# A change to a kernel

A Trainium2 kernel in Tile for eight cores. Each change is traced through the code before it is run; then its result is given, and at the end why.

## The inputs

From the reference program:

~~~python
D_MODEL = 1024
BATCH = 1
SEQ = 2048
DEPTH = 1
HEAD_DIM = 64
FOX_HEADS = 8
DIFF_HEADS = 4
FOX_WIDTH = FOX_HEADS * HEAD_DIM
DIFF_WIDTH = DIFF_HEADS * 2 * HEAD_DIM
MIX_WIDTH = FOX_WIDTH + DIFF_WIDTH
IN_WIDTH = 3 * FOX_WIDTH + FOX_HEADS + 3 * DIFF_WIDTH
D_FF = ((8 * D_MODEL // 3 + 255) // 256) * 256
BLOCK_Q = 128
EPS = 1e-6
kernel_name = "fox_diffattn_hybrid_adaln"
_drawn_inputs = setup_float32
def setup_float32(seed: int = 0) -> dict:
    key = jax.random.key(0)
    ks = jax.random.split(key, 20)
    f32 = jnp.float32
    nrm = lambda k, shape, s: jax.random.normal(k, shape, f32) * s
    d = D_MODEL
    return {
        "x": nrm(ks[0], (BATCH, SEQ, d), 1.0),
        "c": nrm(ks[1], (BATCH, d), 1.0),
        "ln1_g": 1.0 + nrm(ks[2], (DEPTH, d), 0.02),
        "ln2_g": 1.0 + nrm(ks[3], (DEPTH, d), 0.02),
        "w_ada": nrm(ks[4], (DEPTH, d, 6 * d), 0.5 * d ** -0.5),
        "b_ada": nrm(ks[5], (DEPTH, 6 * d), 0.02),
        "w_in": nrm(ks[6], (DEPTH, d, IN_WIDTH), d ** -0.5),
        "b_f": 1.5 + nrm(ks[7], (DEPTH, FOX_HEADS), 0.1),
        "fox_qk_g": 1.0 + nrm(ks[8], (DEPTH, 2, HEAD_DIM), 0.02),
        "diff_qk_g": 1.0 + nrm(ks[9], (DEPTH, 2, HEAD_DIM), 0.02),
        "diff_lam": nrm(ks[10], (DEPTH, 4, HEAD_DIM), 0.1),
        "diff_norm_g": 1.0 + nrm(ks[11], (DEPTH, 2 * HEAD_DIM), 0.02),
        "w_out": nrm(ks[12], (DEPTH, MIX_WIDTH, d), MIX_WIDTH ** -0.5),
        "w_gate": nrm(ks[13], (DEPTH, d, D_FF), d ** -0.5),
        "w_up": nrm(ks[14], (DEPTH, d, D_FF), d ** -0.5),
        "w_down": nrm(ks[15], (DEPTH, D_FF, d), D_FF ** -0.5),
    }
def setup_float32(seed=0):
    import zlib
    import numpy as np
    out = dict(_drawn_inputs(seed))
    spreads = {}
    factors = {'ln1_g': 8.0,
     'ln2_g': 8.0,
     'b_f': 8.0,
     'fox_qk_g': 8.0,
     'diff_qk_g': 8.0,
     'diff_lam': 3.723,
     'diff_norm_g': 26.131}
    for name, (base, spread) in spreads.items():
        noise = np.random.default_rng([zlib.crc32(name.encode()), seed]).standard_normal(out[name].shape)
        drawn = base * np.exp(spread * noise) if base else spread * noise
        out[name] = __import__('jax').numpy.asarray(drawn.astype(out[name].dtype))
    for name, factor in factors.items():
        out[name] = (out[name] * factor).astype(out[name].dtype)
    return out
def setup_inputs():
    return {k: jnp.asarray(v).astype(jnp.bfloat16) for k, v in setup_float32(0).items()}
~~~

## The kernel

This version passes the check below.

~~~python
import numpy as np
import concourse.bass as bass
import concourse.tile as tile
from concourse import mybir
AF = mybir.ActivationFunctionType
ALU = mybir.AluOpType
AX = mybir.AxisListType
BF = mybir.dt.bfloat16
FH = mybir.dt.float16
F32 = mybir.dt.float32
PSUM = bass.MemoryType.PSUM
ALL = [list(range(8))]
D = 1024
S = 2048
NF = 22
EPS = 1e-6
SC = 64.0
NEG = -1.0e30
def input_shard_spec():
    return {}
def kernel(tc, ins, outs):
    nc = tc.nc
    out = outs[0]
    pid = nc.sync.partition_id()
    slopes = np.array([2.0 ** (-2.0 * (r // 2 + 1)) for r in range(8)])
    pidx = np.arange(128)
    tab = np.zeros((8, 128, 18), np.float32)
    for r in range(8):
        for t in range(16):
            tab[r, :, t] = slopes[r] / SC * (128 * t + pidx)
        tab[r, :, 16] = 1.0 if r % 2 == 0 else 0.0
        tab[r, :, 17] = 0.0 if r % 2 == 0 else 1.0
    tabd = nc.inline_tensor(tab, name="percore")
    cst = np.zeros((128, 4, 128), np.float32)
    cst[:, 0] = np.eye(128)
    cst[:, 1] = pidx[:, None] <= pidx[None, :]
    cst[:, 2] = np.where(pidx[:, None] <= pidx[None, :], 0.0, NEG)
    cst[:, 3] = np.where(pidx[None, :] <= pidx[:, None], 0.0, NEG)
    cstd = nc.inline_tensor(cst, name="consts")
    with (
        tc.tile_pool(name="perm", bufs=1) as perm,
        tc.tile_pool(name="psum", bufs=1, space=PSUM) as pp,
        tc.tile_pool(name="dram", bufs=1, space=bass.MemoryType.DRAM) as dram,
    ):
        csf = perm.tile([128, 2, 128], F32, name="csf")
        idf = csf[:, 0, :]
        trif = csf[:, 1, :]
        idb = perm.tile([128, 128], BF, name="idb")
        idh = perm.tile([128, 128], FH, name="idh")
        onesf = perm.tile([128, 128], F32, name="onesf")
        onesb = perm.tile([128, 128], BF, name="onesb")
        pc = perm.tile([128, 18], F32, name="pc")
        nc.vector.memset(onesf[:], 1.0)
        nc.vector.memset(onesb[:], 1.0)
        gate = perm.tile([128, 8, 2816], BF, name="gate")
        wout = perm.tile([128, 8, D], BF, name="wout", tag="wo")
        recv = [perm.tile([128, 8, 192], BF, name=f"recv{g}") for g in range(2)]
        xown = perm.tile([128, 2, D], BF, name="xown")
        x2 = perm.tile([128, 2, D], F32, name="x2")
        g1b = perm.tile([128, D], BF, name="g1b")
        g2b = perm.tile([128, D], BF, name="g2b")
        mod48 = perm.tile([128, 48], F32, name="mod48")
        r16 = perm.tile([128, 16], F32, name="r16")
        a1 = perm.tile([128, 8], F32, name="a1")
        a2 = perm.tile([128, 8], F32, name="a2")
        vecT = perm.tile([128, 65], F32, name="vecT")
        small = perm.tile([128, 64], F32, name="small")
        modrow = perm.tile([4, 128], F32, name="modrow")
        modrow2 = perm.tile([4, 128], F32, name="modrow2")
        gdn = perm.tile([128, 1], F32, name="gdn")
        mhalf = perm.tile([128, 1], F32, name="mhalf")
        nc.vector.memset(mhalf[:], -0.5)
        epsc = perm.tile([128, 1], F32, name="epsc")
        nc.vector.memset(epsc[:], EPS)
        def rstd_ln(dst, ssq, n):
            nc.scalar.activation(dst, ssq, AF.Ln, bias=epsc[:], scale=1.0 / n)
            nc.scalar.activation(dst, dst, AF.Exp, scale=-0.5)
        def rstd_of(dst, ssq, n):
            nc.gpsimd.tensor_scalar(dst, ssq, 1.0 / n, EPS, ALU.mult, ALU.add)
            nc.gpsimd.tensor_tensor(dst, dst, mhalf[:, 0:1].to_broadcast(list(dst.shape)) if len(dst.shape) == 2 else mhalf[:, 0:1].unsqueeze(2).to_broadcast(list(dst.shape)), ALU.pow)
        nc.scalar.preload_act_table_set("natural_log_exp_and_others")
        attp = tc.tile_pool(name="attp", bufs=1)
        att = attp.__enter__()
        earlyp = tc.tile_pool(name="early", bufs=1, side="right")
        early = earlyp.__enter__()
        x0 = ins["x"][0]
        vecc = early.tile([8, 128], BF, name="vecc")
        vec = early.tile([128, 128], BF, name="vec")
        modrecv = early.tile([4, 8, 128], F32, name="modrecv", tag="u", bufs=2)
        modrecv2 = att.tile([4, 8, 128], F32, name="modrecv2")
        cmask = att.tile([128, 512], BF, name="cmask")
        maskT = att.tile([128, 128], BF, name="maskT")
        nc.scalar.dma_start(csf[:], cstd[:, 0:2, :])
        nc.scalar.dma_start(vecc[:], ins["c"][0].rearrange("(a b) -> a b", b=128))
        wada = early.tile([128, 8, 256], BF, name="wada", tag="xT2")
        wsrc = ins["w_ada"][0].rearrange("(k p) n -> p k n", p=128)
        nc.sync.dma_start(wada[:], wsrc[:, :, bass.ds(pid * 256, 256)])
        xst = early.tile([128, 2, D], BF, name="xst", tag="xT1")
        nc.sync.dma_start(xst[:], x0[bass.ds(pid * 256, 256), :].rearrange("(q p) d -> p q d", p=128))
        nc.scalar.dma_start(vec[0:8, :], ins["ln1_g"][0].rearrange("(a b) -> a b", b=128))
        nc.scalar.dma_start(vec[16:64, :], ins["b_ada"][0].rearrange("(a b) -> a b", b=128))
        nc.scalar.dma_start(vec[8:16, :], ins["ln2_g"][0].rearrange("(a b) -> a b", b=128))
        nc.scalar.dma_start(vec[64:65, :], ins["diff_norm_g"][0].unsqueeze(0))
        xn = []
        def loadx(t):
            xt = early.tile([128, D], BF, name=f"xn{t}", tag="xn", bufs=5)
            nc.sync.dma_start(xt[:], x0[128 * t:128 * t + 128, :])
            xn.append(xt)
        for t in range(4):
            loadx(t)
        wraw = early.tile([128, 8, 449], BF, name="wraw")
        w0 = ins["w_in"][0].rearrange("(k p) n -> p k n", p=128)
        for dst, n, off in ((0, 64, pid * 64), (64, 64, pid * 64 + 512), (128, 64, pid * 64 + 1544),
                            (192, 64, pid * 64 + 2056), (256, 1, pid + 1536), (257, 64, pid * 64 + 1024),
                            (321, 128, (pid // 2) * 128 + 2568)):
            nc.sync.dma_start(wraw[:, :, dst:dst + n], w0[:, :, bass.ds(off, n)], allow_slow_non_contiguous=True)
        bfb = early.tile([128, 1], BF, name="bfb")
        nc.sync.dma_start(bfb[:], ins["b_f"][:, bass.ds(pid, 1)].to_broadcast([128, 1]), allow_slow_non_contiguous=True)
        nc.sync.dma_start(pc[:], tabd[bass.ds(pid, 1), :, :].rearrange("a p c -> (a p) c"))
        gqt = early.tile([4, 64], BF, name="gqt")
        nc.sync.dma_start(gqt[0:2, :], ins["fox_qk_g"][0])
        nc.sync.dma_start(gqt[2:4, :], ins["diff_qk_g"][0])
        lamb = early.tile([128, 4, 64], BF, name="lamb")
        nc.sync.dma_start(lamb[:], ins["diff_lam"][:].to_broadcast([128, 4, 64]))
        csl = early.tile([128, 2, 128], F32, name="csl")
        nc.sync.dma_start(csl[:], cstd[:, 2:4, :])
        wadb = early.tile([128, 8, 512], BF, name="wadb", tag="xT3")
        for t in range(4, 16):
            loadx(t)
            if t == 7:
                nc.sync.dma_start(wadb[:], wsrc[:, :, bass.ds(pid * 512 + 2048, 512)])
        nc.vector.tensor_copy(idb[:], idf)
        nc.vector.tensor_copy(idh[:], idf)
        xv = x0.rearrange("(g a s p) d -> g a s p d", g=2, a=8, s=8)
        for g in range(2):
            nc.sync.dma_start(
                xown[:, g, :],
                xv[g][:, bass.ds(pid, 1), :, :].rearrange("a s p d -> a (s p) d"),
            )
        nc.sync.dma_start(wout[:], ins["w_out"][0].rearrange("(k p) n -> p k n", p=128))
        gsrc = ins["w_gate"][0].rearrange("(k p) n -> p k n", p=128)
        for k in range(8):
            nc.sync.dma_start(gate[:, k, :], gsrc[:, k, :])
        xT = {}
        def xtrans(t):
            c, q = divmod(t, 4)
            if q == 0:
                xT[c] = early.tile([128, 8, 512], BF, name=f"xT{c}", tag=f"xT{c}")
            ps = pp.tile([128, 8, 128], BF, name="psx", tag=("s1", "s2")[t % 2], bufs=2)
            for k in range(8):
                nc.tensor.transpose(ps[:, k, :], xn[t][:, 128 * k:128 * k + 128], idb[:])
            if t >= 4 or t % 2 == 1:
                nc.scalar.copy(xT[c][:, :, 128 * q:128 * q + 128], ps[:])
            else:
                nc.vector.tensor_copy(xT[c][:, :, 128 * q:128 * q + 128], ps[:])
        psc = pp.tile([128, 8], BF, name="psc", tag="tp")
        nc.tensor.transpose(psc[:], vecc[:], idb[0:8, 0:8])
        cT = small[:, 24:32]
        nc.vector.tensor_copy(cT, psc[:])
        nc.vector.tensor_scalar(small[:, 0:8], cT, -1.0, 80.0, ALU.mult, ALU.min)
        nc.scalar.activation(small[:, 0:8], small[:, 0:8], AF.Exp)
        nc.vector.tensor_scalar(small[:, 0:8], small[:, 0:8], 1.0, None, ALU.add)
        nc.vector.reciprocal(small[:, 8:16], small[:, 0:8])
        condh = perm.tile([128, 8], FH, name="condh")
        nc.vector.tensor_tensor(condh[:], cT, small[:, 8:16], ALU.mult)
        for t in range(4):
            xtrans(t)
        psm = pp.tile([128, 8], F32, name="psm", tag="u")
        for j in range(2):
            for k in range(8):
                nc.tensor.matmul(psm[:, j:j + 1], wada[:, k, 128 * j:128 * j + 128], condh[:, k:k + 1],
                                 start=(k == 0), stop=(k == 7))
        junk = early.tile([128, 2, D], BF, name="junk", tag="wp")
        ss = small[:, 16:18]
        nc.vector.tensor_tensor_reduce(junk[:, 0, :], xst[:, 0, :], xst[:, 0, :], 1.0, 0.0, ALU.mult, ALU.add, ss[:, 0:1])
        nc.scalar.activation(junk[:, 1, :], xst[:, 1, :], AF.Square, accum_out=ss[:, 1:2])
        pay = perm.tile([128, 4], F32, name="pay")
        rstd_ln(pay[:, 2:4], ss, D)
        nc.vector.tensor_copy(pay[:, 0:2], psm[:, 0:2])
        psr = pp.tile([4, 128], F32, name="psr", tag="tp")
        nc.tensor.transpose(psr[:], pay[:], idf)
        nc.vector.tensor_copy(modrow[:], psr[:])
        with tc.collective(replica_groups=ALL, shared_outs=[modrecv[:]], sems=1) as cc:
            inc = cc.remote_dma_broadcast_einops(modrecv[:], modrow[:], remote_sem=cc.sems[0], repeat="R p f -> S p R f")
            cc.wait_inc(cc.sems[0], inc, acquire=[modrecv[:]])
        psv = pp.tile([128, 80], BF, name="psv", tag="tp")
        nc.tensor.transpose(psv[:, 0:65], vec[0:65, :], idb[0:65, 0:65])
        nc.vector.tensor_copy(vecT[:], psv[:, 0:65])
        psb = pp.tile([128, 8, 4], F32, name="psb", tag="tp")
        for r in range(8):
            nc.tensor.transpose(psb[:, r, :], modrecv[:, r, :], csf[0:4, 0, 0:4])
        nc.vector.tensor_tensor(mod48[:, 0:16].rearrange("p (r j) -> p r j", j=2), psb[:, :, 0:2],
                                vecT[:, 16:32].rearrange("p (r j) -> p r j", j=2), ALU.add)
        nc.vector.tensor_copy(r16[:].rearrange("p (r j) -> p r j", j=2), psb[:, :, 2:4])
        nc.vector.scalar_tensor_tensor(a1[:], mod48[:, 8:16], 1.0, vecT[:, 0:8], ALU.add, ALU.mult)
        wp = early.tile([128, 8, 449], FH, name="wp", tag="wp")
        for k in range(8):
            nc.vector.tensor_scalar(wp[:, k, :], wraw[:, k, :], a1[:, k:k + 1], None, ALU.mult)
        shb = early.tile([128, 8, 128], FH, name="shb")
        nc.vector.tensor_copy(shb[:], mod48[:, 0:8].unsqueeze(2).to_broadcast([128, 8, 128]))
        bbc = early.tile([128, 449], F32, name="bbc")
        def bias():
            psbias = pp.tile([128, 449], F32, name="psbias", tag="tp")
            for k in range(8):
                nc.tensor.matmul(psbias[:], shb[:, k, :], wraw[:, k, :], start=(k == 0), stop=(k == 7))
            nc.vector.tensor_copy(bbc[:], psbias[:])
            nc.vector.tensor_tensor(bbc[:, 256:257], bbc[:, 256:257], bfb[:], ALU.add)
        psg = pp.tile([64, 4], BF, name="psg", tag="tp")
        nc.tensor.transpose(psg[:], gqt[:], idb[0:4, 0:4])
        gk = perm.tile([128, 2], F32, name="gk")
        gt4 = perm.tile([64, 4], F32, name="gt4")
        nc.vector.tensor_copy(gt4[:], psg[:])
        nc.vector.memset(gk[:], 1.0)
        for i in range(2):
            nc.vector.scalar_tensor_tensor(gk[0:64, i:i + 1], gt4[:, 2 * i:2 * i + 1], 0.125,
                                           gt4[:, 2 * i + 1:2 * i + 2], ALU.mult, ALU.mult)
        lprod = early.tile([128, 2, 64], F32, name="lprod")
        lsum = early.tile([128, 2], F32, name="lsum")
        sj = perm.tile([128, 1], F32, name="sj")
        lv = lamb[:].rearrange("p (a b) f -> p a b f", b=2)
        nc.vector.tensor_tensor(lprod[:], lv[:, :, 0, :], lv[:, :, 1, :], ALU.mult)
        nc.vector.tensor_reduce(lsum[:], lprod[:], axis=AX.X, op=ALU.add)
        nc.scalar.activation(lsum[:], lsum[:], AF.Exp)
        nc.vector.tensor_tensor(sj[:], lsum[:, 1:2], lsum[:, 0:1], ALU.subtract)
        nc.vector.tensor_scalar(sj[:], sj[:], -0.2, None, ALU.add)
        nc.vector.scalar_tensor_tensor(sj[:], sj[:], pc[:, 17:18], pc[:, 16:17], ALU.mult, ALU.add)
        nc.vector.memset(cmask[:, 0:384], 0.0)
        nc.vector.tensor_copy(cmask[:, 384:512], csl[:, 1, :])
        nc.vector.tensor_copy(maskT[:], csl[:, 0, :])
        V = att.tile([128, 16, 194], BF, name="V")
        nc.gpsimd.memset(V[:, :, 0:1], 1.0)
        nc.gpsimd.memset(V[:, :, 193:194], 1.0)
        stg = [early.tile([128, 4, 4, 128], FH, name=f"stg{i}") for i in range(2)]
        mst = [att.tile([128, 4, 128], FH, name=f"mst{i}") for i in range(2)]
        for i in range(2):
            nc.gpsimd.memset(stg[i][:, :, :, 64:128], 0.0)
            nc.gpsimd.memset(stg[i][:, :, 0, 64:66], SC)
            nc.gpsimd.memset(stg[i][:, :, 2, 64:65], SC)
            nc.gpsimd.memset(stg[i][:, :, 1, 96:97], SC)
            nc.gpsimd.memset(stg[i][:, :, 3, 96:97], SC)
            nc.gpsimd.memset(mst[i][:], 0.0)
        Q, K = [], []
        for c in range(4):
            Q.append(att.tile([128, 2, 512], FH, name=f"Q{c}"))
            K.append(att.tile([128, 2, 512], FH, name=f"K{c}"))
        carry = att.tile([128, 5], F32, name="carry")
        nc.vector.memset(carry[:, 0:1], 0.0)
        def inproj(c):
            u = early.tile([128, 4, 257], F32, name="u", tag="u", bufs=2)
            ssq = early.tile([128, 4, 4], F32, name="ssq", tag="ssq", bufs=2)
            for q in range(4):
                t = 4 * c + q
                ps = pp.tile([128, 449], F32, name="psu", tag=("u", "po0", "po1")[t % 3])
                for k in range(8):
                    nc.tensor.matmul(ps[:], xT[c][:, k, 128 * q:128 * q + 128], wp[:, k, :], start=(k == 0), stop=(k == 7))
                    if k == 3:
                        yield 4 * 449
                if c == 0 and q == 0:
                    bias()
                nc.vector.scalar_tensor_tensor(u[:, q, :], ps[:, 0:257], r16[:, t:t + 1], bbc[:, 0:257], ALU.mult, ALU.add)
                nc.vector.scalar_tensor_tensor(V[:, t, 1:193], ps[:, 257:449], r16[:, t:t + 1], bbc[:, 257:449], ALU.mult, ALU.add)
                sq = early.tile([128, 4, 64], F32, name="sq", tag="sq", bufs=2)
                nc.scalar.activation(sq[:], u[:, q, 0:256].rearrange("p (a b) -> p a b", b=64), AF.Square)
                nc.vector.tensor_reduce(ssq[:, q, :], sq[:], axis=AX.X, op=ALU.add)
                yield 4 * 449
            rs = early.tile([128, 4, 4], F32, name="rs", tag="rs", bufs=2)
            rstd_ln(rs[:], ssq[:], 64)
            az = early.tile([128, 4], F32, name="az", tag="az", bufs=2)
            lf = early.tile([128, 4], F32, name="lf", tag="lf", bufs=2)
            zf = u[:, :, 256]
            nc.vector.scalar_tensor_tensor(az[:], zf, -1.0, zf, ALU.mult, ALU.min)
            nc.scalar.activation(az[:], az[:], AF.Exp)
            nc.scalar.activation(az[:], az[:], AF.Ln, bias=1.0)
            nc.vector.scalar_tensor_tensor(lf[:], zf, 0.0, az[:], ALU.min, ALU.subtract)
            lfs[c] = lf
            nc.gpsimd.tensor_copy(lfp[c][:, 0:1], carry[:, c:c + 1])
            for q in range(4):
                dst = lfp[c][:, q + 1:q + 2] if q < 3 else carry[:, c + 1:c + 2]
                nc.gpsimd.tensor_tensor(dst, lfp[c][:, q:q + 1], lf[:, q:q + 1], ALU.add)
            st = stg[c % 2]
            nc.gpsimd.tensor_copy(st[:, :, 3, 64], pc[:, 4 * c:4 * c + 4])
            for q in range(4):
                eng = nc.gpsimd if q % 2 == 0 else nc.vector
                eng.tensor_tensor(st[:, q, :, 0:64], u[:, q, 0:256].rearrange("p (a b) -> p a b", b=64),
                                  rs[:, q, :].unsqueeze(2).to_broadcast([128, 4, 64]), ALU.mult)
        lfs = {}
        lfp = [early.tile([128, 4], F32, name=f"lfp{c}") for c in range(4)]
        def qkt(c):
            st, lf = stg[c % 2], lfs[c]
            pscum = pp.tile([128, 4], F32, name="pscum", tag="tp")
            nc.tensor.matmul(pscum[:], trif, lf[:], start=True, stop=False)
            nc.tensor.matmul(pscum[:], onesf[:], lfp[c][:], start=False, stop=True)
            nc.vector.tensor_scalar(st[:, :, 1, 64], pscum[:], -1.0 / SC, None, ALU.mult)
            nc.vector.scalar_tensor_tensor(st[:, :, 1, 65], pscum[:], -1.0 / SC, st[:, :, 1, 64], ALU.mult, ALU.subtract)
            yield 1024
            for base, dst, tg in ((0, Q, "tp"), (1, K, "s2")):
                ps = pp.tile([128, 2, 512], FH, name="psq", tag=tg, bufs=(1 if tg == "tp" else 2))
                for m in range(2):
                    for q in range(4):
                        nc.tensor.transpose(ps[:, m, 128 * q:128 * q + 128], st[:, q, base + 2 * m, :], idh[:])
                    if dst is K:
                        nc.scalar.activation(K[c][:, m, :], ps[:, m, :], AF.Copy, scale=gk[:, m:m + 1])
                    yield 512
                if dst is Q:
                    nc.vector.tensor_copy(Q[c][:], ps[:])
        def pass1(c):
            pm = att.tile([128, 2, 4, 4], F32, name="pm", tag="pm", bufs=2)
            for m in range(2):
                for q in range(4):
                    for kc in range(c + 1):
                        n = 512 if kc < c else 128 * (q + 1)
                        ps = pp.tile([128, 512], F32, name="ps1", tag="s1", bufs=2)
                        nc.tensor.matmul(ps[:, 0:n], Q[c][:, m, 128 * q:128 * q + 128], K[kc][:, m, 0:n], start=True, stop=True)
                        if kc < c:
                            nc.vector.tensor_reduce(pm[:, m, q, kc:kc + 1], ps[:], axis=AX.X, op=ALU.max)
                        else:
                            jk = att.tile([128, 512], BF, name="jk", tag="jk", bufs=1)
                            nc.vector.tensor_tensor_reduce(jk[:, 0:n], ps[:, 0:n], cmask[:, 512 - n:512], 1.0, NEG, ALU.add, ALU.max, pm[:, m, q, kc:kc + 1])
                        yield n
            yield 1024
            mx = att.tile([128, 2, 4], F32, name="mx", tag="mx", bufs=2)
            nc.vector.tensor_reduce(mx[:], pm[:, :, :, 0:c + 1], axis=AX.X, op=ALU.max)
            ms = mst[c % 2]
            for m, col in ((0, 96), (1, 32)):
                nc.vector.tensor_scalar(ms[:, :, col], mx[:, m, :], -1.0 / SC, None, ALU.mult)
            yield 1024
            ps = pp.tile([128, 512], FH, name="psmx", tag="tp")
            for q in range(4):
                nc.tensor.transpose(ps[:, 128 * q:128 * q + 128], ms[:, q, :], idh[:])
            nc.vector.tensor_copy(Q[c][96:97, 0, :], ps[96:97, :])
            nc.scalar.copy(Q[c][96:97, 1, :], ps[32:33, :])
            yield 512
        def pass2(c):
            po = [pp.tile([128, 512], F32, name=f"po{i}", tag=f"po{i}") for i in range(2)]
            fox = [po[1][:, 129 + 65 * q:129 + 65 * q + 65] for q in range(4)]
            dif = [po[0][:, 129 * q:129 * q + 129] for q in range(3)] + [po[1][:, 0:129]]
            started = [False, False]
            nk = 4 * c + 4
            def pv(m, kt, q0, pt):
                for q in range(q0, 4):
                    if m == 0:
                        o, b, rhs = fox[q], 1, V[:, kt, 0:65]
                    else:
                        o, b, rhs = dif[q], (0 if q < 3 else 1), V[:, kt, 65:194]
                    nc.tensor.matmul(o, pt[:, 128 * (q - q0):128 * (q - q0) + 128], rhs, start=not started[b],
                                     stop=(kt == 4 * c + q), skip_group_check=True)
                    started[b] = True
                return (4 - q0) * (65 if m == 0 else 129)
            pend = []
            for m in (0, 1):
                for kt in range(nk):
                    q0 = max(0, kt - 4 * c)
                    n = 512 - 128 * q0
                    ps = pp.tile([128, 512], F32, name="ps2", tag="s2", bufs=2)
                    kc, ki = divmod(kt, 4)
                    nc.tensor.matmul(ps[:, 0:n], K[kc][:, m, 128 * ki:128 * ki + 128], Q[c][:, m, 128 * q0:512], start=True, stop=(kt < 4 * c))
                    if kt >= 4 * c:
                        nc.tensor.matmul(ps[:, 0:128], idb[:], maskT[:], start=False, stop=True)
                    pt = att.tile([128, 512], BF, name="pt", tag="pt", bufs=4)
                    nc.scalar.activation(pt[:, 0:n], ps[:, 0:n], AF.Exp)
                    pend.append((m, kt, q0, pt))
                    yield n
                    if len(pend) > 2:
                        yield pv(*pend.pop(0))
            while pend:
                yield pv(*pend.pop(0))
            at = att.tile([128, 4, 192], BF, name="at", tag="at", bufs=2)
            ri = att.tile([128, 8], F32, name="ri", tag="ri", bufs=2)
            fx = po[1][:, 129:389].rearrange("p (q e) -> p q e", e=65)
            d3 = po[0][:, 0:387].rearrange("p (q e) -> p q e", e=129)
            nc.vector.reciprocal(ri[:, 0:4], fx[:, :, 0])
            nc.vector.reciprocal(ri[:, 4:7], d3[:, :, 128])
            nc.vector.reciprocal(ri[:, 7:8], po[1][:, 128:129])
            nc.vector.tensor_scalar(ri[:, 4:8], ri[:, 4:8], sj[:], None, ALU.mult)
            nc.vector.tensor_tensor(at[:, :, 0:64], fx[:, :, 1:65], ri[:, 0:4].unsqueeze(2).to_broadcast([128, 4, 64]), ALU.mult)
            nc.vector.tensor_tensor(at[:, 0:3, 64:192], d3[:, :, 0:128], ri[:, 4:7].unsqueeze(2).to_broadcast([128, 3, 128]), ALU.mult)
            nc.vector.tensor_scalar(at[:, 3, 64:192], po[1][:, 0:128], ri[:, 7:8], None, ALU.mult)
            rv = recv[c // 2][64 * (c % 2):64 * (c % 2) + 64, :, :]
            with tc.collective(replica_groups=ALL, shared_outs=[rv], sems=1) as cc:
                inc = cc.remote_dma_broadcast_einops(rv, at[:], remote_sem=cc.sems[0], rearrange="R (S pl) q c -> S (q pl) R c")
                cc.wait_inc(cc.sems[0], inc, acquire=[rv])
            yield 0
        def xtr(c):
            for t in range(4 * c, 4 * c + 4):
                xtrans(t)
                yield 1024
        def mods2a():
            psm2 = pp.tile([128, 8], F32, name="psm2", tag="tp")
            for j in range(4):
                for k in range(8):
                    nc.tensor.matmul(psm2[:, j:j + 1], wadb[:, k, 128 * j:128 * j + 128], condh[:, k:k + 1],
                                     start=(k == 0), stop=(k == 7))
            pay2 = perm.tile([128, 4], F32, name="pay2")
            nc.vector.tensor_copy(pay2[:], psm2[:, 0:4])
            yield 512
            psr2 = pp.tile([4, 128], F32, name="psr2", tag="tp")
            nc.tensor.transpose(psr2[:], pay2[:], idf)
            nc.vector.tensor_copy(modrow2[:], psr2[:])
            yield 512
        def chain(*gs):
            for g in gs:
                yield from g
        T_IN = 4 * 8 * 449
        T_QK = 1024 + 2048
        T_X = 4096
        def tot1(c):
            return 8 * 512 * c + 2 * 1280 + 512 + 2048
        def tot2(c):
            return (8 * c) * 512 + 2 * 1280 + (16 * c + 10) * 194
        def merge(*streams):
            live = [[0, tot, g, a, b] for g, tot, a, b in streams]
            while live:
                s = min(live, key=lambda e: e[3] + (e[4] - e[3]) * e[0] / e[1])
                try:
                    s[0] += next(s[2])
                except StopIteration:
                    live.remove(s)
        msched = tc.manual_schedule(engines={mybir.EngineType.PE})
        msched.__enter__()
        merge((inproj(0), T_IN, 0, 1), (xtr(1), T_X, 0.2, 1))
        merge((inproj(1), T_IN, 0, 1), (xtr(2), T_X, 0, 0.9), (qkt(0), T_QK, 0.45, 1))
        merge((inproj(2), T_IN, 0, 1), (xtr(3), T_X, 0.4, 1), (chain(qkt(1)), T_QK, 0.45, 1), (pass1(0), tot1(0), 0, 0.6), (mods2a(), 1024, 0.1, 0.3))
        with tc.collective(replica_groups=ALL, shared_outs=[modrecv2[:]], sems=1) as cc:
            inc = cc.remote_dma_broadcast_einops(modrecv2[:], modrow2[:], remote_sem=cc.sems[0], repeat="R p f -> S p R f")
            cc.wait_inc(cc.sems[0], inc, acquire=[modrecv2[:]])
        merge((inproj(3), T_IN, 0, 0.8), (qkt(2), T_QK, 0.3, 0.7), (pass1(1), tot1(1), 0, 1))
        merge((pass2(0), tot2(0), 0, 0.3), (qkt(3), T_QK, 0.3, 0.6), (pass1(2), tot1(2), 0, 1))
        earlyp.__exit__(None, None, None)
        latep = tc.tile_pool(name="late", bufs=1, side="right", reuse_waits="tile")
        late = latep.__enter__()
        up = late.tile([128, 8, 2816], BF, name="up")
        usrc = ins["w_up"][0].rearrange("(k p) n -> p k n", p=128)
        for k in range(8):
            nc.sync.dma_start(up[:, k, :], usrc[:, k, :])
        def mods2():
            psb = pp.tile([128, 8, 4], F32, name="psb2", tag="tp")
            for r in range(8):
                nc.tensor.transpose(psb[:, r, :], modrecv2[:, r, :], csf[0:4, 0, 0:4])
            nc.vector.tensor_tensor(mod48[:, 16:48].rearrange("p (r j) -> p r j", j=4), psb[:],
                                    vecT[:, 32:64].rearrange("p (r j) -> p r j", j=4), ALU.add)
            nc.vector.scalar_tensor_tensor(a2[:], mod48[:, 32:40], 1.0, vecT[:, 8:16], ALU.add, ALU.mult)
            nc.vector.tensor_scalar(gdn[:], vecT[:, 64:65], 0.8, None, ALU.mult)
            yield 512
            for dst, base, f in ((g1b, 16, 1.0), (g2b, 40, 0.5)):
                for h in range(2):
                    dg = late.tile([128, 4, 128], BF, name="dg", tag="dg", bufs=2)
                    psd = pp.tile([128, 512], F32, name="psd", tag="u")
                    for i in range(4):
                        nc.vector.tensor_scalar(dg[:, i, :], idb[:], mod48[:, base + 4 * h + i:base + 4 * h + i + 1], f, ALU.mult, ALU.mult)
                    nc.tensor.matmul(psd[:], onesb[:], dg[:].rearrange("p a b -> p (a b)"), start=True, stop=True)
                    nc.scalar.copy(dst[:, 512 * h:512 * h + 512], psd[:])
                    yield 512
        h2T = [None, None]
        def outproj(g):
            rv = recv[g][:].rearrange("p (h j) c -> p h j c", j=2)
            dsum = late.tile([128, 4, 128], F32, name="dsum", tag="dsum", bufs=1)
            nc.vector.tensor_tensor(dsum[:], rv[:, :, 0, 64:192], rv[:, :, 1, 64:192], ALU.add)
            dsq = late.tile([128, 4, 128], F32, name="dsq", tag="yt", bufs=2)
            nc.scalar.activation(dsq[:], dsum[:], AF.Square)
            s4 = late.tile([128, 4], F32, name="s4", tag="s4", bufs=2)
            nc.vector.tensor_reduce(s4[:], dsq[:], axis=AX.X, op=ALU.add)
            rstd_of(s4[:], s4[:], 128)
            dn = late.tile([128, 4, 128], BF, name="dn", tag="dn", bufs=1)
            nc.vector.tensor_tensor(dn[:], dsum[:], s4[:].unsqueeze(2).to_broadcast([128, 4, 128]), ALU.mult)
            yield 1024
            ps = pp.tile([128, 8, 128], BF, name="psmt", tag="tp")
            fo = late.tile([128, 4, 128], BF, name="fo", tag="fo", bufs=1)
            nc.gpsimd.tensor_copy(fo[:].rearrange("p a (j c) -> p a j c", j=2), rv[:, :, :, 0:64])
            for k in range(4):
                nc.tensor.transpose(ps[:, k, :], fo[:, k, :], idb[:])
            for k in range(4):
                nc.tensor.transpose(ps[:, 4 + k, :], dn[:, k, :], idb[:])
            yield 1024
            mixT = late.tile([128, 8, 128], BF, name="mixT", tag="mh", bufs=1)
            nc.vector.tensor_copy(mixT[:, 0:4, :], ps[:, 0:4, :])
            nc.vector.tensor_scalar(mixT[:, 4:8, :], ps[:, 4:8, :], gdn[:], None, ALU.mult)
            for h in range(2):
                po = pp.tile([128, 512], F32, name="pso", tag=("u" if g == 0 else f"po{h}"))
                for k in range(8):
                    nc.tensor.matmul(po[:], mixT[:, k, :], wout[:, k, 512 * h:512 * h + 512], start=(k == 0), stop=(k == 7))
                    yield 512
                hs = slice(512 * h, 512 * h + 512)
                nc.vector.tensor_tensor(x2[:, g, hs], po[:], g1b[:, hs], ALU.mult)
                nc.vector.tensor_tensor(x2[:, g, hs], x2[:, g, hs], xown[:, g, hs], ALU.add)
            s1 = late.tile([128, 1], F32, name="s1", tag="s1t", bufs=2)
            hn = late.tile([128, D], BF, name="hn", tag="mh", bufs=1)
            nc.scalar.activation(hn[:], x2[:, g, :], AF.Square, accum_out=s1[:])
            rstd_of(s1[:], s1[:], D)
            nc.scalar.activation(hn[:], x2[:, g, :], AF.Copy, scale=s1[:])
            yield 4096
            ps = pp.tile([128, 8, 128], BF, name="psht", tag="tp")
            for k in range(8):
                nc.tensor.transpose(ps[:, k, :], hn[:, 128 * k:128 * k + 128], idb[:])
            ht = late.tile([128, 8, 128], BF, name=f"h2T{g}")
            for k in range(8):
                nc.vector.tensor_scalar(ht[:, k, :], ps[:, k, :], a2[:, k:k + 1], mod48[:, 24 + k:25 + k], ALU.mult, ALU.add)
            h2T[g] = ht
            yield 1024
        T_O = 1024 + 1024 + 8192 + 4096 + 1024
        acts = [None, None]
        ntile = [0]
        def gateup(g, tags, lo, hi):
            if lo == 0:
                acts[g] = late.tile([128, NF, 128], BF, name=f"actT{g}")
            actT = acts[g]
            for f0 in range(lo, hi, 2):
                tg = tags[ntile[0] % len(tags)]
                ntile[0] += 1
                ps = pp.tile([128, 4, 128], F32, name="pgu", tag=tg, bufs=(2 if tg in ("s1", "s2") else 1))
                for w, b in ((gate, 0), (up, 2)):
                    for i in range(2):
                        f = f0 + i
                        for k in range(8):
                            nc.tensor.matmul(ps[:, b + i, :], w[:, k, 128 * f:128 * f + 128], h2T[g][:, k, :], start=(k == 0), stop=(k == 7))
                        yield 1024
                sl = late.tile([128, 2, 128], F32, name="sl", tag="sl", bufs=3)
                nc.scalar.activation(sl[:], ps[:, 0:2, :], AF.Tanh, scale=0.5)
                nc.vector.scalar_tensor_tensor(sl[:], sl[:], 1.0, ps[:, 0:2, :], ALU.add, ALU.mult)
                nc.vector.tensor_tensor(actT[:, f0:f0 + 2, :], sl[:], ps[:, 2:4, :], ALU.mult)
        GU = 4096 // 2
        merge((pass2(1), tot2(1), 0, 1))
        merge((pass2(2), tot2(2), 0, 1), (pass1(3), tot1(3), 0, 0.9), (mods2(), 512 * 5, 0, 0.3), (outproj(0), T_O, 0.4, 1))
        merge((pass2(3), tot2(3), 0, 1), (gateup(0, ("u", "s1", "s1"), 0, 12), 12 * GU, 0.1, 1))
        attp.__exit__(None, None, None)
        late2p = tc.tile_pool(name="late2", bufs=1, reuse_waits="tile")
        late2 = late2p.__enter__()
        down = late2.tile([128, NF, D], BF, name="down")
        dsrc = ins["w_down"][0].rearrange("(f p) n -> p f n", p=128)
        for f in range(0, NF, 2):
            nc.sync.dma_start(down[:, f:f + 2, :], dsrc[:, f:f + 2, :])
        def downp(g):
            actT = acts[g]
            og8g = perm.tile([128, 2, 8, 512], BF, name=f"og8{g}", tag="wo")
            for h in range(2):
                py = pp.tile([128, 512], F32, name="py", tag=f"po{h}")
                for f in range(NF):
                    nc.tensor.matmul(py[:], actT[:, f, :], down[:, f, 512 * h:512 * h + 512], start=(f == 0), stop=(f == NF - 1))
                    yield 512
                hs = slice(512 * h, 512 * h + 512)
                og = late.tile([128, 512], BF, name="og", tag="og", bufs=2)
                yt = late.tile([128, 512], F32, name="yt", tag="yt", bufs=2)
                nc.vector.tensor_tensor(yt[:], py[:], g2b[:, hs], ALU.mult)
                nc.vector.tensor_tensor(og[:], yt[:], x2[:, g, hs], ALU.add)
                og8 = og8g[:, h]
                with tc.collective(replica_groups=ALL, shared_outs=[og8], sems=1) as cc:
                    inc = cc.remote_dma_broadcast_einops(og8, og[:], remote_sem=cc.sems[0], repeat="R p f -> S p R f")
                    cc.wait_inc(cc.sems[0], inc, acquire=[og8])
                ov = out[0].rearrange("(g a s p) d -> g a p s d", g=2, a=8, s=8)
                for a in range(8):
                    nc.sync.dma_start(ov[g, a][:, :, hs], og8[16 * a:16 * a + 16, :, :])
        merge((gateup(0, ("u", "s1", "s1"), 12, NF), 10 * GU, 0, 0.9), (outproj(1), T_O, 0.5, 1))
        merge((downp(0), 22528, 0, 1))
        merge((gateup(1, ("u", "s1", "s1", "s2", "s2"), 0, NF), NF * GU, 0, 1))
        merge((downp(1), 22528, 0, 1))
        msched.__exit__(None, None, None)
        late2p.__exit__(None, None, None)
        latep.__exit__(None, None, None)
~~~

## The check

Each version is built for the chip and then run in the instruction-level simulator with its race detector on. The run must end, and the outputs must be finite and agree with the reference within bounds. A version can fail by a data race, a semaphore race, a deadlock, NaN or inf, wrong values, a read of memory that it has not written, or a refusal by the build. The simulator fills memory that was never written with NaN and refuses most reads of bytes that still belong to an earlier tile. Tile gives a tile its slot at its first write; tiles of one tag take their slots in the order in which the code first writes them, while other ready work may be reordered; a deadlock over slots is found when the kernel is built. The race detector takes semaphore waits and drains, with what follows from them, as order. Queue order serves between TensorE's matmuls and transposes, except in the row-tile case below; on another engine it does not order a compute instruction's write after an earlier compute instruction's read, whatever the distance. It also counts as data races, when nothing orders them, two engines on one PSUM bank and 32-partition quadrant, reads included; two matmuls from different row tiles of one tiling mode into one bank and quadrant; and two Pool instructions in which different Q7 cores both read or both write the same 16 partitions, the cores being counted from each operand's start partition. A wait on an engine's compute instruction covers its earlier compute instructions. Most reads of SBUF or PSUM bytes last written under another tensor's name are refused, padding included.

## Change 1, to the kernel above

~~~diff
--- before.py
+++ after.py
@@ -146,7 +146,7 @@
             c, q = divmod(t, 4)
             if q == 0:
                 xT[c] = early.tile([128, 8, 512], BF, name=f"xT{c}", tag=f"xT{c}")
-            ps = pp.tile([128, 8, 128], BF, name="psx", tag=("s1", "s2")[t % 2], bufs=2)
+            ps = pp.tile([128, 8, 128], BF, name="psx", tag="s", bufs=4)
             for k in range(8):
                 nc.tensor.transpose(ps[:, k, :], xn[t][:, 128 * k:128 * k + 128], idb[:])
             if t >= 4 or t % 2 == 1:
@@ -253,16 +253,18 @@
                 ps = pp.tile([128, 449], F32, name="psu", tag=("u", "po0", "po1")[t % 3])
                 for k in range(8):
                     nc.tensor.matmul(ps[:], xT[c][:, k, 128 * q:128 * q + 128], wp[:, k, :], start=(k == 0), stop=(k == 7))
-                    if k == 3:
-                        yield 4 * 449
+                    if k % 2 == 1 and k < 7:
+                        yield 2 * 449
                 if c == 0 and q == 0:
                     bias()
                 nc.vector.scalar_tensor_tensor(u[:, q, :], ps[:, 0:257], r16[:, t:t + 1], bbc[:, 0:257], ALU.mult, ALU.add)
-                nc.vector.scalar_tensor_tensor(V[:, t, 1:193], ps[:, 257:449], r16[:, t:t + 1], bbc[:, 257:449], ALU.mult, ALU.add)
+                vt = early.tile([128, 192], F32, name="vt", tag="vt", bufs=2)
+                nc.scalar.activation(vt[:], ps[:, 257:449], AF.Copy, scale=r16[:, t:t + 1])
+                nc.gpsimd.tensor_tensor(V[:, t, 1:193], vt[:], bbc[:, 257:449], ALU.add)
                 sq = early.tile([128, 4, 64], F32, name="sq", tag="sq", bufs=2)
                 nc.scalar.activation(sq[:], u[:, q, 0:256].rearrange("p (a b) -> p a b", b=64), AF.Square)
                 nc.vector.tensor_reduce(ssq[:, q, :], sq[:], axis=AX.X, op=ALU.add)
-                yield 4 * 449
+                yield 2 * 449
             rs = early.tile([128, 4, 4], F32, name="rs", tag="rs", bufs=2)
             rstd_ln(rs[:], ssq[:], 64)
             az = early.tile([128, 4], F32, name="az", tag="az", bufs=2)
@@ -293,8 +295,8 @@
             nc.vector.tensor_scalar(st[:, :, 1, 64], pscum[:], -1.0 / SC, None, ALU.mult)
             nc.vector.scalar_tensor_tensor(st[:, :, 1, 65], pscum[:], -1.0 / SC, st[:, :, 1, 64], ALU.mult, ALU.subtract)
             yield 1024
-            for base, dst, tg in ((0, Q, "tp"), (1, K, "s2")):
-                ps = pp.tile([128, 2, 512], FH, name="psq", tag=tg, bufs=(1 if tg == "tp" else 2))
+            for base, dst, tg in ((0, Q, "tp"), (1, K, "s")):
+                ps = pp.tile([128, 2, 512], FH, name="psq", tag=tg, bufs=(1 if tg == "tp" else 4))
                 for m in range(2):
                     for q in range(4):
                         nc.tensor.transpose(ps[:, m, 128 * q:128 * q + 128], st[:, q, base + 2 * m, :], idh[:])
@@ -309,7 +311,7 @@
                 for q in range(4):
                     for kc in range(c + 1):
                         n = 512 if kc < c else 128 * (q + 1)
-                        ps = pp.tile([128, 512], F32, name="ps1", tag="s1", bufs=2)
+                        ps = pp.tile([128, 512], F32, name="ps1", tag="s", bufs=4)
                         nc.tensor.matmul(ps[:, 0:n], Q[c][:, m, 128 * q:128 * q + 128], K[kc][:, m, 0:n], start=True, stop=True)
                         if kc < c:
                             nc.vector.tensor_reduce(pm[:, m, q, kc:kc + 1], ps[:], axis=AX.X, op=ALU.max)
@@ -351,7 +353,7 @@
                 for kt in range(nk):
                     q0 = max(0, kt - 4 * c)
                     n = 512 - 128 * q0
-                    ps = pp.tile([128, 512], F32, name="ps2", tag="s2", bufs=2)
+                    ps = pp.tile([128, 512], F32, name="ps2", tag="s", bufs=4)
                     kc, ki = divmod(kt, 4)
                     nc.tensor.matmul(ps[:, 0:n], K[kc][:, m, 128 * ki:128 * ki + 128], Q[c][:, m, 128 * q0:512], start=True, stop=(kt < 4 * c))
                     if kt >= 4 * c:
@@ -397,6 +399,24 @@
             nc.tensor.transpose(psr2[:], pay2[:], idf)
             nc.vector.tensor_copy(modrow2[:], psr2[:])
             yield 512
+        def mods2():
+            psb = pp.tile([128, 8, 4], F32, name="psb2", tag="tp")
+            for r in range(8):
+                nc.tensor.transpose(psb[:, r, :], modrecv2[:, r, :], csf[0:4, 0, 0:4])
+            nc.vector.tensor_tensor(mod48[:, 16:48].rearrange("p (r j) -> p r j", j=4), psb[:],
+                                    vecT[:, 32:64].rearrange("p (r j) -> p r j", j=4), ALU.add)
+            nc.vector.scalar_tensor_tensor(a2[:], mod48[:, 32:40], 1.0, vecT[:, 8:16], ALU.add, ALU.mult)
+            nc.vector.tensor_scalar(gdn[:], vecT[:, 64:65], 0.8, None, ALU.mult)
+            yield 512
+            for dst, base, f in ((g1b, 16, 1.0), (g2b, 40, 0.5)):
+                for h in range(2):
+                    dg = att.tile([128, 4, 128], BF, name="dg", tag="pt", bufs=4)
+                    psd = pp.tile([128, 512], F32, name="psd", tag="u")
+                    for i in range(4):
+                        nc.vector.tensor_scalar(dg[:, i, :], idb[:], mod48[:, base + 4 * h + i:base + 4 * h + i + 1], f, ALU.mult, ALU.mult)
+                    nc.tensor.matmul(psd[:], onesb[:], dg[:].rearrange("p a b -> p (a b)"), start=True, stop=True)
+                    nc.scalar.copy(dst[:, 512 * h:512 * h + 512], psd[:])
+                    yield 512
         def chain(*gs):
             for g in gs:
                 yield from g
@@ -424,7 +444,7 @@
             inc = cc.remote_dma_broadcast_einops(modrecv2[:], modrow2[:], remote_sem=cc.sems[0], repeat="R p f -> S p R f")
             cc.wait_inc(cc.sems[0], inc, acquire=[modrecv2[:]])
         merge((inproj(3), T_IN, 0, 0.8), (qkt(2), T_QK, 0.3, 0.7), (pass1(1), tot1(1), 0, 1))
-        merge((pass2(0), tot2(0), 0, 0.3), (qkt(3), T_QK, 0.3, 0.6), (pass1(2), tot1(2), 0, 1))
+        merge((chain(pass2(0), pass2(1)), tot2(0) + tot2(1), 0, 1), (qkt(3), T_QK, 0.25, 0.6), (pass1(2), tot1(2), 0, 0.9))
         earlyp.__exit__(None, None, None)
         latep = tc.tile_pool(name="late", bufs=1, side="right", reuse_waits="tile")
         late = latep.__enter__()
@@ -432,24 +452,6 @@
         usrc = ins["w_up"][0].rearrange("(k p) n -> p k n", p=128)
         for k in range(8):
             nc.sync.dma_start(up[:, k, :], usrc[:, k, :])
-        def mods2():
-            psb = pp.tile([128, 8, 4], F32, name="psb2", tag="tp")
-            for r in range(8):
-                nc.tensor.transpose(psb[:, r, :], modrecv2[:, r, :], csf[0:4, 0, 0:4])
-            nc.vector.tensor_tensor(mod48[:, 16:48].rearrange("p (r j) -> p r j", j=4), psb[:],
-                                    vecT[:, 32:64].rearrange("p (r j) -> p r j", j=4), ALU.add)
-            nc.vector.scalar_tensor_tensor(a2[:], mod48[:, 32:40], 1.0, vecT[:, 8:16], ALU.add, ALU.mult)
-            nc.vector.tensor_scalar(gdn[:], vecT[:, 64:65], 0.8, None, ALU.mult)
-            yield 512
-            for dst, base, f in ((g1b, 16, 1.0), (g2b, 40, 0.5)):
-                for h in range(2):
-                    dg = late.tile([128, 4, 128], BF, name="dg", tag="dg", bufs=2)
-                    psd = pp.tile([128, 512], F32, name="psd", tag="u")
-                    for i in range(4):
-                        nc.vector.tensor_scalar(dg[:, i, :], idb[:], mod48[:, base + 4 * h + i:base + 4 * h + i + 1], f, ALU.mult, ALU.mult)
-                    nc.tensor.matmul(psd[:], onesb[:], dg[:].rearrange("p a b -> p (a b)"), start=True, stop=True)
-                    nc.scalar.copy(dst[:, 512 * h:512 * h + 512], psd[:])
-                    yield 512
         h2T = [None, None]
         def outproj(g):
             rv = recv[g][:].rearrange("p (h j) c -> p h j c", j=2)
@@ -506,7 +508,7 @@
             for f0 in range(lo, hi, 2):
                 tg = tags[ntile[0] % len(tags)]
                 ntile[0] += 1
-                ps = pp.tile([128, 4, 128], F32, name="pgu", tag=tg, bufs=(2 if tg in ("s1", "s2") else 1))
+                ps = pp.tile([128, 4, 128], F32, name="pgu", tag=tg, bufs=(4 if tg == "s" else 1))
                 for w, b in ((gate, 0), (up, 2)):
                     for i in range(2):
                         f = f0 + i
@@ -518,9 +520,8 @@
                 nc.vector.scalar_tensor_tensor(sl[:], sl[:], 1.0, ps[:, 0:2, :], ALU.add, ALU.mult)
                 nc.vector.tensor_tensor(actT[:, f0:f0 + 2, :], sl[:], ps[:, 2:4, :], ALU.mult)
         GU = 4096 // 2
-        merge((pass2(1), tot2(1), 0, 1))
-        merge((pass2(2), tot2(2), 0, 1), (pass1(3), tot1(3), 0, 0.9), (mods2(), 512 * 5, 0, 0.3), (outproj(0), T_O, 0.4, 1))
-        merge((pass2(3), tot2(3), 0, 1), (gateup(0, ("u", "s1", "s1"), 0, 12), 12 * GU, 0.1, 1))
+        merge((pass2(2), tot2(2), 0, 1), (pass1(3), tot1(3), 0, 0.9))
+        merge((pass2(3), tot2(3), 0, 1), (mods2(), 512 * 5, 0.0, 0.2), (chain(outproj(0), gateup(0, ("u", "s", "s"), 0, 4)), T_O + 4 * GU, 0, 1))
         attp.__exit__(None, None, None)
         late2p = tc.tile_pool(name="late2", bufs=1, reuse_waits="tile")
         late2 = late2p.__enter__()
@@ -548,9 +549,9 @@
                 ov = out[0].rearrange("(g a s p) d -> g a p s d", g=2, a=8, s=8)
                 for a in range(8):
                     nc.sync.dma_start(ov[g, a][:, :, hs], og8[16 * a:16 * a + 16, :, :])
-        merge((gateup(0, ("u", "s1", "s1"), 12, NF), 10 * GU, 0, 0.9), (outproj(1), T_O, 0.5, 1))
+        merge((gateup(0, ("u", "s", "s"), 4, NF), 18 * GU, 0, 0.95), (outproj(1), T_O, 0.5, 1))
         merge((downp(0), 22528, 0, 1))
-        merge((gateup(1, ("u", "s1", "s1", "s2", "s2"), 0, NF), NF * GU, 0, 1))
+        merge((gateup(1, ("u", "s", "s", "s", "s"), 0, NF), NF * GU, 0, 1))
         merge((downp(1), 22528, 0, 1))
         msched.__exit__(None, None, None)
         late2p.__exit__(None, None, None)
~~~

### Trace

1. The diff, hunk by hunk.
- `psx`: tags "s1"/"s2" (2 slots each) become "s" with `bufs=4`.
- `inproj`: yields every two k. V's columns 1:193 now come from an ACT `Copy` into `vt` (early, F32 [128,192], 2 slots) and a Pool add.
- `qkt`, `pass1` and `pass2`: "s1"/"s2" become "s".
- `mods2`: moved ahead of the merges; `dg` becomes an `att` tile under tag "pt" (4 slots); `psd` stays on tag "u".
- Merge 5 now chains `pass2(0)` and `pass2(1)`.
- The old `mods2` in `late` is removed.
- `gateup`: "s" with 4 slots.
- Late merges: `mods2` and `outproj(0)` move from the `pass2(2)` merge to the `pass2(3)` merge; `outproj(0)` now starts at 0 and is followed by `gateup` 0 to 4.
- The tail runs `gateup(0, …, 4, NF)`, and `gateup(1)` uses "s".

2. PSUM banks. "s" takes 4, and "tp", "u", "po0" and "po1" take 1 each: 8 of 8. `psx` is 8*128*2 = 2048 B and `ps1` is 512*4 = 2048 B, so each fits one bank. In "s" only `qkt`'s K tile lives across yields. Its neighbours (`ps1`, `ps2`, `psx`) finish their PE writes in one step, so 4 slots suffice there.

3. SBUF, rounded to 32 B per tile.
- perm: 88544.
- att: 38624 (`dg` fits pt's 1024 B).
- early: 83040 before, plus `vt` 2*768 = 1536, so 84576.
- Sum: 211744, against about 208 KiB. It fits with about 1,100 B left.
- Late phase: perm 88544, `down` 45056 and late 75904 (`dg` gone) make 209504. It fits.

4. The V path. `vt` is written by `nc.scalar.activation(vt[:], ps[:, 257:449], AF.Copy, scale=r16[:, t:t + 1])`; ACT may read PSUM, and the scale is a [P,1] operand. The Pool add reads only SBUF: `vt` and `bbc`. For t=0, `bias()` is called before that line, so `bbc` is already written. V's ones columns 0 and 193 are untouched. PE reads V later through tracked tiles. This closes.

5. "tp" has one slot and `qkt`'s Q tile spans two yields. Does another stream's "tp" tile fall between its two PE steps?
- Merge 3: Q's m=0 step is at key 0.45+0.55/3 = 0.633 and m=1 at 0.725. `psmx` of `pass1(0)` comes near 0.54, and `mods2a` ends by 0.3.
- Merge 4: Q at 0.433 and 0.5; `psmx` near 0.95.
- Merge 5: Q at 0.25+0.35/3 = 0.367 and 0.425; `psmx` of `pass1(2)` near 0.87.
None falls inside; this closes. `inproj` rotates through "u", "po0" and "po1" alone in those merges, so its finer yields collide with nothing there.

6. Tag "pt" shared with `dg`. At `pass2`'s yield after an append, at most 3 `pt` tiles are pending, and one `dg` makes 4. Each `dg` is read by its `psd` matmul in the same step, so it frees without waiting for a later `pv`. With slots taken from the free pool this does not block.

7. Tag "u" in the `pass2(3)` merge. "u" has one slot. `mods2` writes `psd` to "u" in four steps. `outproj(0)` writes `pso` with `tag=("u" if g == 0 else f"po{h}")`, yields after every k, and reads `po` only after k=7. Can a `psd` matmul fall between k=0 and k=7?
The keys follow from `s[3] + (s[4]-s[3])*done/tot`:
- P is `pass2(3)`: tot2(3) = 12288+2560+58*194 = 26100, so 512 adds 0.0196 and a full m=0 `pv` (260) adds 0.0100.
- M is `mods2`: 512/2560*0.2 = 0.04 per step.
- C is the chain: total 15360+8192 = 23552, so 1024 adds 0.0435 and 512 adds 0.0217.

8. The merge by hand; ties go to list order P, M, C.
- P: kt=0, P=0.0196. M: `psb2` on "tp", M=0.04. C: `dsum`, `dn`, C=0.0435.
- P: kt=1, 0.0392; kt=2, 0.0588.
- M (0.04): first `psd` on "u", M=0.08. C (0.0435): `psmt` transposes, C=0.0870.
- P: `pv` 0.0688; kt=3, 0.0884.
- M (0.08): second `psd`, M=0.12.
- C (0.0870): `mixT`, then `pso` h=0, k=0, the first write of the "u" tile; C=0.1087.
- P (0.0884): `pv` 0.0984; kt=4, 0.118.
- C (0.1087): k=1, C=0.1304.
- P (0.118): `pv`, 0.128.
- M (0.12): third `psd`, `pp.tile([128, 512], F32, name="psd", tag="u")`, with its matmul. `pso` has only k=0 and k=1 behind it.

9. Consequence. `msched = tc.manual_schedule(engines={mybir.EngineType.PE})` is open, so PE keeps the written order: `pso` k=0, k=1, then the third `psd` matmul, then `pso` k=2 to 7. The `psd` matmul needs the only "u" slot, which `pso` holds. `pso` is released after `nc.vector.tensor_tensor(x2[:, g, hs], po[:], g1b[:, hs], ALU.mult)`, which needs k=7, queued behind that `psd` matmul. The circle is closed.
Can reordering elsewhere open it? Tiles of one tag are first written in code order, so `psd` cannot take "u" ahead of `pso`. The `dg` writes on DVE and the copy on ACT do not bear on the slot.
The older merge kept these apart: `mods2` ended at 0.3 and `outproj(0)` began at 0.4.

10. Remaining places. `gateup(0, …, 0, 4)` uses "u" too, but follows `outproj(0)` inside the chain. `g1b` is read after k=7 at a key near 0.26, after `mods2` would end at 0.2, so its values would be written. `modrecv2` is received well before `mods2`. In the tail merge, `outproj(1)` uses "po0"/"po1" while `gateup` uses "u" and "s": no clash.

11. Weighing. Space, V's new path, "pt" and "tp" all close. The clash on "u" follows from fixed arithmetic and a fixed PE order, so it holds on every schedule, and the build meets it before any value is computed. The forecast is a slot deadlock in the `pass2(3)` merge between the third `psd` and the open `pso` tile.

Verdict before the run: it deadlocks (chance of passing: 3 in 100).

### Result

The version deadlocked.

~~~text
concourse.bass_interp.DeadlockException: Deadlock detected!
Tile psd_1845 (needed by I-1850, InstMatmult from kernel.py::417) is waiting for a slot of tag 'u' of pool 'psum' (bufs=1); all of that tag's slots are held by pso_1829.
If the tiles on a line above must be live at the same time, raise bufs= for their tag or give some of them another tag.
Core 0, ins I-1851, InstTensorCopy from kernel.py::418 deadlocked waiting for instruction I-1850, InstMatmult from kernel.py::417 to complete in instruction I-1851
Core 0, ins I-1853, InstMatmult from kernel.py::358 deadlocked waiting for instruction I-1850, InstMatmult from kernel.py::417 to start in instruction I-1853
Core 0, ins I-1855, InstActivation from kernel.py::362 deadlocked waiting for instruction I-1853, InstMatmult from kernel.py::358 to complete in instruction I-1855
Core 0, ins I-1856, InstMatmult from kernel.py::482 deadlocked waiting for instruction I-1853, InstMatmult from kernel.py::358 to start in instruction I-1856
Core 0, ins I-1857, InstMatmult from kernel.py::347 deadlocked waiting for instruction I-1856, InstMatmult from kernel.py::482 to start in instruction I-1857
Core 0, ins I-1858, InstMatmult from kernel.py::347 deadlocked waiting for instruction I-1857, InstMatmult from kernel.py::347 to start in instruction I-1858
Core 0, ins I-1859, InstMatmult from kernel.py::347 deadlocked waiting for instruction I-1857, InstMatmult from kernel.py::347 to start in instruction I-1859
Core 0, ins I-1860, InstMatmult from kernel.py::347 deadlocked waiting for instruction I-1859, InstMatmult from /opt
~~~

## Trying a fix

Steps 8 and 9 found this fault. The message confirms it: `psd_1845`, needed by the matmul I-1850, waits for the one slot of tag 'u', which `pso_1829` holds. I-1856 at line 482, in the same PE order, is likely the next `pso` matmul.

~~~diff
--- before.py
+++ after.py
@@ -522,5 +522,5 @@
         GU = 4096 // 2
         merge((pass2(2), tot2(2), 0, 1), (pass1(3), tot1(3), 0, 0.9))
-        merge((pass2(3), tot2(3), 0, 1), (mods2(), 512 * 5, 0.0, 0.2), (chain(outproj(0), gateup(0, ("u", "s", "s"), 0, 4)), T_O + 4 * GU, 0, 1))
+        merge((pass2(3), tot2(3), 0, 1), (mods2(), 512 * 5, 0.0, 0.2), (chain(outproj(0), gateup(0, ("u", "s", "s"), 0, 4)), T_O + 4 * GU, 0.2, 1))
         attp.__exit__(None, None, None)
         late2p = tc.tile_pool(name="late2", bufs=1, reuse_waits="tile")
~~~

The last `psd` step of `mods2` runs at key 0.16, and the chain cannot step before 0.2, so no `psd` falls inside an open `pso`. `gateup` follows in the chain. No tile or byte is added; "tp", "s" and "pt" keep their counts. The risk left is a second fault behind the first: the tail was never scheduled, and V's new path and the race detector were never reached. Both traced clean, so passing is likely. Chance of passing: 85 in 100.

The patched version passed the check.

The pass confirms that keeping every `psd` ahead of the first `pso` matmul cures the deadlock, and that no second fault stood behind it in the check; the patched version was not run on a chip. The trace had not examined the race detector's rules, so "Both traced clean" holds for the tail and V's new path, and only the pass clears the race detector. The patch gives up the overlap of `outproj(0)` with `mods2` and with the first fifth of the `pass2(3)` merge. Putting `mods2()` first inside the `chain` would fix the same order without a window.

## Why change 1 failed

The deciding rule: a one-slot tag stays taken until the last use of its tile, and under `msched` PE keeps the written order. A matmul that needs the slot must therefore not be written between the first and last matmul of the tile that holds it. In the starting kernel the windows of the two streams did not meet: `mods2` ended at 0.3 and `outproj(0)` began at 0.4.

On a chip. The build stops while the instructions are being ordered, so no program exists and nothing reaches a chip.

The trace in hindsight. The forecast of the trace was right, and steps 7 to 9 decided it. The recount agrees: tot2(3) = 26100, chain total 23552, third `psd` at 0.12 after `pso` k=0 and k=1.

Step 2 is false where it says: "In "s" only `qkt`'s K tile lives across yields." `pgu` in `gateup` also takes "s", in two of every three tiles for g=0 and in four of every five for g=1, and spans yields. It is harmless, since `pgu` tiles come one at a time and "s" has four slots.

The pass of the patched version settles the doubts on space, V's new path, "pt" and "tp" in the simulator's check.

To carry over. When a change lets two generators overlap in a merge under a fixed PE order, list every PSUM tag both use whose slots can all be taken, such as a one-slot tag. Compute whether one's matmul that needs a slot falls ahead of PE work that the other's open tile still needs: its remaining matmuls, or a matmul that its reader waits for.
